# A change to a kernel

A Trainium2 kernel in Tile for eight cores. Each change is traced through the code before it is run; then its result is given, and at the end why.

## The inputs

From the reference program:

~~~python
D_MODEL = 1024
BATCH = 1
SEQ = 1024
DEPTH = 1
D_LRU = 1024
LRU_BLOCKS = 4
LRU_BLOCK_W = D_LRU // LRU_BLOCKS
CONV_W = 4
LRU_C = 8.0
D_HGRN = 1024
HGRN_EXPAND = 128
HGRN_HEADS = D_HGRN // HGRN_EXPAND
HGRN_DK = HGRN_EXPAND
HGRN_DV = D_HGRN // HGRN_HEADS
CHUNK = 64
D_MIX = D_LRU + D_HGRN
D_IN = 2 * D_LRU + 4 * D_HGRN
EPS = 1e-6
kernel_name = 'hymba_style_rglru_hgrn2_block'
_drawn_inputs = setup_float32
def setup_float32(seed: int = 0) -> dict:
    key = jax.random.key(0)
    ks = jax.random.split(key, 14)
    f32 = jnp.float32
    def nrm(k, shape, scale):
        return scale * jax.random.normal(k, shape, f32)
    x = nrm(ks[0], (BATCH, SEQ, D_MODEL), 1.0)
    pre_norm_w = 1.0 + nrm(ks[1], (DEPTH, D_MODEL), 0.05)
    w_in = nrm(ks[2], (DEPTH, D_MODEL, D_IN), D_MODEL ** -0.5)
    conv_w = nrm(ks[3], (DEPTH, CONV_W, D_LRU), CONV_W ** -0.5)
    conv_b = nrm(ks[4], (DEPTH, D_LRU), 0.01)
    lru_w_a = nrm(ks[5], (DEPTH, LRU_BLOCKS, LRU_BLOCK_W, LRU_BLOCK_W), LRU_BLOCK_W ** -0.5)
    lru_b_a = nrm(ks[6], (DEPTH, LRU_BLOCKS, LRU_BLOCK_W), 0.01)
    lru_w_x = nrm(ks[7], (DEPTH, LRU_BLOCKS, LRU_BLOCK_W, LRU_BLOCK_W), LRU_BLOCK_W ** -0.5)
    lru_b_x = nrm(ks[8], (DEPTH, LRU_BLOCKS, LRU_BLOCK_W), 0.01)
    a_pow_c = jax.random.uniform(ks[9], (DEPTH, D_LRU), f32, 0.9, 0.999)
    s = a_pow_c ** (1.0 / LRU_C)
    lru_lambda = jnp.log(s) - jnp.log1p(-s)
    hgrn_lb_logits = nrm(ks[10], (DEPTH + 1, D_HGRN), 0.1)
    hgrn_gnorm_w = 1.0 + nrm(ks[11], (DEPTH, D_HGRN), 0.05)
    w_out = nrm(ks[12], (DEPTH, D_MIX, D_MODEL), D_MIX ** -0.5)
    post_norm_w = 1.0 + nrm(ks[13], (DEPTH, D_MODEL), 0.05)
    return {'x': x, 'pre_norm_w': pre_norm_w, 'w_in': w_in, 'conv_w': conv_w, 'conv_b': conv_b,
            'lru_w_a': lru_w_a, 'lru_b_a': lru_b_a, 'lru_w_x': lru_w_x, 'lru_b_x': lru_b_x,
            'lru_lambda': lru_lambda, 'hgrn_lb_logits': hgrn_lb_logits, 'hgrn_gnorm_w': hgrn_gnorm_w,
            'w_out': w_out, 'post_norm_w': post_norm_w}
def setup_float32(seed=0):
    import zlib
    import numpy as np
    out = dict(_drawn_inputs(seed))
    spreads = {}
    factors = {'lru_b_a': 64.0, 'lru_b_x': 49.826, 'hgrn_lb_logits': 6.672}
    for name, (base, spread) in spreads.items():
        noise = np.random.default_rng([zlib.crc32(name.encode()), seed]).standard_normal(out[name].shape)
        drawn = base * np.exp(spread * noise) if base else spread * noise
        out[name] = jnp.asarray(drawn.astype(out[name].dtype))
    for name, factor in factors.items():
        out[name] = (out[name] * factor).astype(out[name].dtype)
    return out
def setup_inputs():
    return {k: jnp.asarray(v).astype(jnp.bfloat16) for k, v in setup_float32(0).items()}
~~~

## The kernel

This version passes the check below.

~~~python
import numpy as np
import concourse.bass as bass
from concourse import mybir
BF = mybir.dt.bfloat16
F32 = mybir.dt.float32
AF = mybir.ActivationFunctionType
OP = mybir.AluOpType
GROUPS = [list(range(8))]
EPS = 1e-6
NL = 6
def input_shard_spec():
    return {}
def _masks():
    s = np.arange(32)[:, None]
    t = np.arange(32)[None, :]
    m = np.zeros((128, NL, 32), np.float32)
    for lv in range(NL):
        if lv == 0:
            k = (s == t)
        else:
            h = 1 << (lv - 1)
            k = (s // (2 * h) == t // (2 * h)) & ((s // h) % 2 == 0) & ((t // h) % 2 == 1)
        m[:, lv, :] = np.tile(k.astype(np.float32), (4, 1))
    return m
def kernel(tc, ins, outs):
    nc = tc.nc
    out = outs[0]
    x = ins["x"]
    w_in = ins["w_in"]
    pid = nc.partition_id()
    par = pid % 2
    own = pid * 128
    prt = nc.s_assert_within((pid + 1 - par * 2) * 128, 0, 896)
    from contextlib import ExitStack
    with ExitStack() as st:
        cp = st.enter_context(tc.sbuf_pool(name="const", bufs=1))
        wp = st.enter_context(tc.sbuf_pool(name="work", bufs=2))
        cas = st.enter_context(tc.sbuf_pool(name="cas", bufs=2))
        pm = st.enter_context(tc.psum_pool(name="pm", bufs=3))
        psm = st.enter_context(tc.psum_pool(name="psm", bufs=1))
        pmi = st.enter_context(tc.psum_pool(name="pmi", bufs=3))
        xs = [cp.tile([128, 4, 1024], BF, name=f"xs{h}") for h in range(2)]
        for tt in range(8):
            nc.sync.dma_start(out=xs[tt // 4][:, tt % 4, :], in_=x[0, tt * 128:(tt + 1) * 128, :])
        pb = cp.tile([128, 24], BF, name="pb")
        ncg = nc.gpsimd
        ncg.dma_start(out=pb[:, 16:24], in_=ins["pre_norm_w"][0, :].rearrange("(t p) -> p t", p=128), allow_slow_non_contiguous=True)
        cw = ins["conv_w"][0, :, :].rearrange("k c -> c k")
        lbl = ins["hgrn_lb_logits"][:, :].rearrange("k c -> c k")
        ncg.dma_start(out=pb[:, 13:15], in_=lbl[bass.ds(own, 128), :], allow_slow_non_contiguous=True)
        def col(dst, ap, off):
            ncg.dma_start(out=pb[:, dst:dst + 1], in_=ap[bass.ds(off, 128)].unsqueeze(1), allow_slow_non_contiguous=True)
        col(12, ins["lru_lambda"][0, :], own)
        ncg.dma_start(out=pb[:, 0:4], in_=cw[bass.ds(own, 128), :], allow_slow_non_contiguous=True)
        ncg.dma_start(out=pb[:, 4:8], in_=cw[bass.ds(prt, 128), :], allow_slow_non_contiguous=True)
        col(8, ins["conv_b"][0, :], own)
        col(9, ins["conv_b"][0, :], prt)
        col(10, ins["lru_b_a"][0, :, :].flatten(), own)
        col(11, ins["lru_b_x"][0, :, :].flatten(), own)
        col(15, ins["hgrn_gnorm_w"][0, :], own)
        wi = w_in[0, :, :].rearrange("(t p) c -> p t c", p=128)
        goff = {"lx": own, "lp": prt, "gate": own + 1024, "q": own + 2048, "f": own + 3072, "v": own + 4096, "hg": own + 5120}
        wsb = {}
        for g in ["f", "q", "lx", "lp", "v", "gate", "hg"]:
            wsb[g] = cp.tile([128, 8, 128], BF, name="w_" + g)
            nc.scalar.dma_start(out=wsb[g][:], in_=wi[:, :, bass.ds(goff[g], 128)])
        wg = {}
        for g, nm in (("a", "lru_w_a"), ("x", "lru_w_x")):
            wg[g] = cp.tile([128, 2, 128], BF, name="wg_" + g)
            flat = ins[nm][0, :, :, :].rearrange("n h k -> (n h) k")
            nc.sync.dma_start(out=wg[g][:, 0, :], in_=flat[bass.ds(own, 128), bass.ds(par * 128, 128)])
            nc.sync.dma_start(out=wg[g][:, 1, :], in_=flat[bass.ds(prt, 128), bass.ds(par * 128, 128)])
        mtab = nc.inline_tensor(_masks(), name="mtab")
        mf = cp.tile([128, NL, 32], F32, name="mf")
        nc.sync.dma_start(out=mf[:], in_=mtab[:, :, :])
        mk = cp.tile([128, NL, 32], mybir.dt.int32, name="mk")
        nc.vector.tensor_copy(mk[:], mf[:])
        idt = nc.inline_tensor(np.eye(128, dtype=np.float32), name="idt")
        idf = cp.tile([128, 128], F32, name="idf")
        nc.sync.dma_start(out=idf[:], in_=idt[:, :])
        ident = cp.tile([128, 128], BF, name="ident")
        nc.vector.tensor_copy(ident[:], idf[:])
        pair = np.zeros((128, 128), np.float32)
        for i in range(128):
            for j in range(128):
                if i % 64 == j % 64:
                    pair[i, j] = 1.0 / 1024
        prt_t = nc.inline_tensor(pair, name="pairt")
        pairs = cp.tile([128, 128], F32, name="pairs")
        nc.sync.dma_start(out=pairs[:], in_=prt_t[:, :])
        ones = cp.tile([128, 128], BF, name="ones")
        nc.vector.memset(ones[:], 1.0 / 128)
        epsb = cp.tile([128, 2], F32, name="epsb")
        nc.vector.memset(epsb[:, 0:1], EPS)
        nc.vector.memset(epsb[:, 1:2], float(np.log(0.5)))
        tiny = cp.tile([128, 1], F32, name="tiny")
        nc.vector.memset(tiny[:], 1e-19)
        wo = cp.tile([128, 16, 1024], BF, name="wo")
        wov = ins["w_out"][0, :, :].rearrange("(t p) c -> p t c", p=128)
        for i in range(8):
            nc.sync.dma_start(out=wo[:, 2 * i:2 * i + 2, :], in_=wov[:, 2 * i:2 * i + 2, :])
        wpb = cp.tile([128, 512], BF, name="wpb")
        xr = cp.tile([128, 2, 512], BF, name="xr")
        for c in range(2):
            nc.sync.dma_start(out=wpb[64 * c:64 * c + 64, :], in_=ins["post_norm_w"][0:1, c * 512:(c + 1) * 512].to_broadcast([64, 512]))
            for h in range(2):
                nc.sync.dma_start(out=xr[64 * c:64 * c + 64, h, :], in_=x[0, bass.ds(pid * 64 + h * 512, 64), c * 512:(c + 1) * 512])
        pf = cp.tile([128, 24], F32, name="pf")
        nc.vector.tensor_copy(pf[:, 16:24], pb[:, 16:24])
        nc.vector.tensor_copy(pf[:, 0:16], pb[:, 0:16])
        dv = cp.tile([128, 12], F32, name="dv")
        sp = cp.tile([128, 1], F32, name="sp")
        nc.scalar.activation(sp[:], pf[:, 12:13], AF.Softplus, scale=-1.0)
        nc.vector.tensor_scalar(dv[:, 0:1], sp[:], -4.0, None, OP.mult)
        nc.vector.tensor_scalar(dv[:, 1:2], sp[:], 4.0, None, OP.mult)
        nc.vector.tensor_scalar(dv[:, 2:3], sp[:], -8.0, None, OP.mult)
        nc.vector.tensor_scalar(dv[:, 3:5], pf[:, 10:12], 0.5, None, OP.mult)
        ld = cp.tile([128, 2], F32, name="ld")
        nc.vector.tensor_tensor(ld[:, 0:1], pf[:, 13:14], pf[:, 14:15], OP.subtract)
        nc.scalar.activation(ld[:, 1:2], ld[:, 0:1], AF.Tanh, scale=0.5)
        nc.vector.tensor_scalar(dv[:, 5:6], ld[:, 1:2], 0.25, 0.75, OP.mult, OP.add)
        nc.vector.tensor_scalar(dv[:, 6:7], ld[:, 1:2], -0.25, 0.25, OP.mult, OP.add)
        nc.vector.tensor_scalar(dv[:, 7:8], ld[:, 1:2], 0.25, -0.25, OP.mult, OP.add)
        c1, nc1, c2, hba, hbx, fA, fB, nfB = (dv[:, i:i + 1] for i in range(8))
        uT = [cp.tile([128, 8, 512], BF, name=f"uT{h}") for h in range(2)]
        lxs = cp.tile([128, 1027], BF, name="lxs")
        lps = cp.tile([128, 1027], BF, name="lps")
        nc.gpsimd.memset(lxs[:, 0:3], 0.0)
        nc.gpsimd.memset(lps[:, 0:3], 0.0)
        hs = cp.tile([128, 1024], F32, name="hs")
        S = cp.tile([128, 128], F32, name="S")
        nc.gpsimd.memset(S[:], 0.0)
        sfull = [cp.tile([128, 4, 128], BF, name=f"sfull{h}") for h in range(2)]
        for h in range(2):
            nc.gpsimd.memset(sfull[h][:], 0.0)
        Y = [cp.tile([128, 8, 2, 64], BF, name=f"Y{h}") for h in range(2)]
        Yr = [cp.tile([128, 8, 2, 64], BF, name=f"Yr{h}") for h in range(2)]
        og = [cp.tile([128, 512], BF, name=f"og{h}") for h in range(2)]
        OG = [cp.tile([128, 8, 512], BF, name=f"OG{h}") for h in range(2)]
        def phase_a(h):
            ss = wp.tile([128, 4], F32, name="ss")
            junk = wp.tile([128, 1024], BF, name="junk")
            for t in range(4):
                nc.scalar.activation(junk[:], xs[h][:, t, :], AF.Square, accum_out=ss[:, t:t + 1])
            l = wp.tile([128, 4], F32, name="lnx")
            nc.scalar.activation(l[:], ss[:], AF.Ln, bias=epsb[:, 0:1], scale=1.0 / 1024)
            rs = wp.tile([128, 4], F32, name="rsx")
            nc.scalar.activation(rs[:], l[:], AF.Exp, scale=-0.5)
            dg = wp.tile([128, 4, 128], BF, name="dg")
            for t in range(4):
                nc.vector.tensor_scalar(dg[:, t, :], ident[:], rs[:, t:t + 1], None, OP.mult)
            for d in range(8):
                p = pm.tile([128, 512], F32, name="mm")
                for t in range(4):
                    nc.tensor.matmul(p[:, t * 128:(t + 1) * 128], lhsT=xs[h][:, t, d * 128:(d + 1) * 128], rhs=dg[:, t, :], start=True, stop=True)
                if d % 2 == 0:
                    nc.vector.tensor_scalar(uT[h][:, d, :], p[:], pf[:, 16 + d:17 + d], None, OP.mult)
                else:
                    nc.scalar.activation(uT[h][:, d, :], p[:], AF.Copy, scale=pf[:, 16 + d:17 + d])
        def proj(h, g):
            p = pm.tile([128, 512], F32, name="mm")
            for d in range(8):
                nc.tensor.matmul(p[:], lhsT=wsb[g][:, d, :], rhs=uT[h][:, d, :], start=(d == 0), stop=(d == 7))
            return p
        def half(h):
            sl = slice(h * 512, (h + 1) * 512)
            p = proj(h, "f")
            tf = wp.tile([128, 512], F32, name="tf")
            nc.scalar.activation(tf[:], p[:], AF.Tanh, scale=0.5)
            f = wp.tile([128, 512], F32, name="f")
            nc.vector.tensor_scalar(f[:], tf[:], fB, fA, OP.mult, OP.add)
            k0 = wp.tile([128, 512], BF, name="k0")
            nc.scalar.activation(k0[:], tf[:], AF.Identity, bias=fB, scale=nfB)
            p = proj(h, "q")
            q = wp.tile([128, 512], BF, name="q")
            nc.scalar.activation(q[:], p[:], AF.Silu)
            xcs = []
            for g, dst, ci in (("lx", lxs, 0), ("lp", lps, 1)):
                p = proj(h, g)
                nc.scalar.activation(dst[:, 3 + h * 512:3 + (h + 1) * 512], p[:], AF.Copy)
                acc = wp.tile([128, 512], F32, name="acc" + g)
                b = h * 512
                nc.vector.tensor_scalar(acc[:], dst[:, b:b + 512], pf[:, 4 * ci:4 * ci + 1], pf[:, 8 + ci:9 + ci], OP.mult, OP.add)
                for kk in (1, 2):
                    nc.vector.scalar_tensor_tensor(acc[:], dst[:, b + kk:b + kk + 512], pf[:, 4 * ci + kk:4 * ci + kk + 1], acc[:], OP.mult, OP.add)
                xc = wp.tile([128, 512], BF, name="xc" + g)
                nc.vector.scalar_tensor_tensor(xc[:], dst[:, b + 3:b + 515], pf[:, 4 * ci + 3:4 * ci + 4], acc[:], OP.mult, OP.add)
                xcs.append(xc)
            p = pm.tile([128, 512], F32, name="mm")
            for c in range(4):
                for d in range(8):
                    nc.tensor.matmul(p[:, c * 128:(c + 1) * 128], lhsT=uT[h][:, d, c * 128:(c + 1) * 128], rhs=wsb["v"][:, d, :], start=(d == 0), stop=(d == 7))
            v = wp.tile([128, 4, 128], BF, name="v")
            nc.scalar.activation(v[:].rearrange("p a b -> p (a b)"), p[:], AF.Copy)
            p = proj(h, "gate")
            gl = wp.tile([128, 512], BF, name="gl")
            nc.scalar.activation(gl[:], p[:], AF.Silu)
            p = proj(h, "hg")
            gh = wp.tile([128, 512], BF, name="gh")
            nc.scalar.activation(gh[:], p[:], AF.Silu)
            tr = []
            for g, b in (("a", hba), ("x", hbx)):
                p = pm.tile([128, 512], F32, name="mm")
                for j in range(2):
                    nc.tensor.matmul(p[:], lhsT=wg[g][:, j, :], rhs=xcs[j][:], start=(j == 0), stop=(j == 1))
                t_ = wp.tile([128, 512], F32, name="t" + g)
                nc.scalar.activation(t_[:], p[:], AF.Tanh, bias=b, scale=0.5)
                tr.append(t_)
            th = wp.tile([128, 512], F32, name="th")
            nc.scalar.activation(th[:], tr[0][:], AF.Tanh, bias=nc1, scale=nc1)
            Q = cas.tile([128, 512], BF, name="Q0")
            nc.vector.tensor_tensor(Q[:], q[:], f[:], OP.mult)
            K = k0
            T = f
            sd_ps = psm.tile([128, NL * 128], F32, name="sd")
            sdv = sd_ps[:].rearrange("p (l c t) -> p l c t", l=NL, c=4)
            for lv in range(NL):
                Kl = k0 if lv == 0 else K
                Ql = q if lv == 0 else Q
                for c in range(4):
                    for g in range(4):
                        o = c * 128 + g * 32
                        nc.tensor.matmul(sdv[32 * g:32 * g + 32, lv, c, :], lhsT=Kl[:, o:o + 32], rhs=Ql[:, o:o + 32], start=True, stop=True, tile_position=(0, 32 * g))
                if lv == 0:
                    continue
                Q, K, T = step(Q, K, T, lv - 1)
            rect = pmi.tile([128, 4, 32], F32, name="mi")
            for c in range(4):
                for g in (0, 2):
                    o = c * 128 + g * 32
                    nc.tensor.matmul(rect[32 * g:32 * g + 32, c, :], lhsT=K[:, o:o + 32], rhs=Q[:, o + 32:o + 64], start=True, stop=True, tile_position=(0, 32 * g))
            sf = sfull[h]
            nc.scalar.activation(sf[0:32, :, 32:64], rect[0:32, :, :], AF.Copy)
            nc.scalar.activation(sf[64:96, :, 96:128], rect[64:96, :, :], AF.Copy)
            Q, K, T = step(Q, K, T, 5)
            rect = pmi.tile([64, 4, 64], F32, name="mi")
            for c in range(4):
                o = c * 128
                nc.tensor.matmul(rect[:, c, :], lhsT=K[:, o:o + 64], rhs=Q[:, o + 64:o + 128], start=True, stop=True)
            nc.scalar.activation(sf[0:64, :, 64:128], rect[:, :, :], AF.Copy)
            Q, K, T = step(Q, K, T, 6)
            sdg = wp.tile([128, 4, 32], BF, name="sdg")
            nc.gpsimd.memset(sdg[:], 0.0)
            for lv in range(NL):
                nc.vector.copy_predicated(sdg[:], mk[:, lv, :].unsqueeze(1).to_broadcast([128, 4, 32]), sdv[:, lv, :, :])
            for g in range(4):
                nc.vector.tensor_copy(sf[32 * g:32 * g + 32, :, 32 * g:32 * g + 32], sdg[32 * g:32 * g + 32, :, :])
            kt_ps = pmi.tile([128, 4, 128], BF, name="mi")
            for c in range(4):
                nc.tensor.transpose(kt_ps[:, c, :], K[:, c * 128:(c + 1) * 128], ident[:])
            kt = wp.tile([128, 4, 128], BF, name="kt")
            nc.scalar.activation(kt[:], kt_ps[:], AF.Copy)
            kv = pmi.tile([128, 4, 128], F32, name="mi")
            for c in range(4):
                nc.tensor.matmul(kv[:, c, :], lhsT=kt[:, c, :], rhs=v[:, c, :], start=True, stop=True)
            sbf = wp.tile([128, 4, 128], BF, name="sbf")
            for c in range(4):
                nc.gpsimd.tensor_copy(sbf[:, c, :], S[:])
                nc.vector.scalar_tensor_tensor(S[:], S[:], T[:, c:c + 1], kv[:, c, :], OP.mult, OP.add)
            oT = pmi.tile([128, 512], F32, name="mi")
            for c in range(4):
                cs = slice(c * 128, (c + 1) * 128)
                nc.tensor.matmul(oT[:, cs], lhsT=v[:, c, :], rhs=sf[:, c, :], start=True, stop=False)
                nc.tensor.matmul(oT[:, cs], lhsT=sbf[:, c, :], rhs=Q[:, cs], start=False, stop=True)
            a = wp.tile([128, 512], F32, name="a")
            a2 = wp.tile([128, 512], F32, name="a2")
            nc.scalar.activation(a[:], tr[0][:], AF.Exp, bias=c1, scale=c1)
            nc.scalar.activation(a2[:], tr[0][:], AF.Exp, bias=c2, scale=c2)
            m = a2
            nc.vector.scalar_tensor_tensor(m[:], a2[:], 1.0, th[:], OP.add, OP.mult)
            lm = m
            nc.scalar.activation(lm[:], m[:], AF.Ln, bias=tiny[:])
            sq = m
            nc.scalar.activation(sq[:], lm[:], AF.Exp, bias=epsb[:, 1:2], scale=0.5)
            xi = wp.tile([128, 512], F32, name="xi")
            nc.vector.scalar_tensor_tensor(xi[:], tr[1][:], 1.0, xcs[0][:], OP.add, OP.mult)
            u = xi
            nc.gpsimd.tensor_tensor(u[:], xi[:], sq[:], OP.mult)
            nc.vector.tensor_tensor_scan(hs[:, sl], a[:], u[:], 0.0 if h == 0 else hs[:, 511:512], OP.mult, OP.add)
            nc.gpsimd.tensor_tensor(Y[h][:, :, 0, :], hs[:, sl].rearrange("p (s t) -> p s t", s=8), gl[:].rearrange("p (s t) -> p s t", s=8), OP.mult)
            osq = wp.tile([128, 512], BF, name="osq")
            nc.scalar.activation(osq[:], oT[:], AF.Square)
            ms = pmi.tile([128, 512], F32, name="mi")
            nc.tensor.matmul(ms[:], lhsT=ones[:], rhs=osq[:], start=True, stop=True)
            lo = wp.tile([128, 512], F32, name="lo")
            nc.scalar.activation(lo[:], ms[:], AF.Ln, bias=epsb[:, 0:1])
            ro = lo
            nc.scalar.activation(ro[:], lo[:], AF.Exp, scale=-0.5)
            on = osq
            nc.vector.tensor_tensor(on[:], oT[:], ro[:], OP.mult)
            nc.vector.scalar_tensor_tensor(Y[h][:, :, 1, :], on[:].rearrange("p (s t) -> p s t", s=8), pf[:, 15:16], gh[:].rearrange("p (s t) -> p s t", s=8), OP.mult, OP.mult)
        def step(Q, K, T, l):
            n = 1 << l
            nb = 512 // (2 * n)
            v4 = lambda a_: a_[:].rearrange("p (b two n) -> p b two n", two=2, n=n)
            Tv = T[:, 0:512 // n].rearrange("p (b two) -> p b two", two=2)
            Q2 = cas.tile([128, 512], BF, name="Qc")
            K2 = cas.tile([128, 512], BF, name="Kc")
            T2 = cas.tile([128, 256], F32, name="Tc")
            nc.vector.tensor_tensor(T2[:, 0:nb], Tv[:, :, 0], Tv[:, :, 1], OP.mult)
            nc.vector.tensor_tensor(v4(Q2)[:, :, 1, :], v4(Q)[:, :, 1, :], Tv[:, :, 0:1].to_broadcast([128, nb, n]), OP.mult)
            nc.vector.tensor_tensor(v4(K2)[:, :, 0, :], v4(K)[:, :, 0, :], Tv[:, :, 1:2].to_broadcast([128, nb, n]), OP.mult)
            nc.gpsimd.tensor_copy(v4(Q2)[:, :, 0, :], v4(Q)[:, :, 0, :])
            nc.gpsimd.tensor_copy(v4(K2)[:, :, 1, :], v4(K)[:, :, 1, :])
            return Q2, K2, T2
        def exchange(h):
            with tc.collective(replica_groups=GROUPS, shared_outs=[Yr[h][:]], sems=1) as cc:
                (recv,) = cc.sems
                inc = cc.remote_dma_broadcast_einops(Yr[h][:].rearrange("p r j t -> p r (j t)"), Y[h][:].rearrange("p s j t -> p s (j t)"), remote_sem=recv, rearrange="R p S f -> S p R f")
                cc.wait_inc(recv, inc, acquire=[Yr[h][:]])
        def outproj(h):
            yps = pm.tile([128, 512], F32, name="mm")
            n = 0
            for j in range(2):
                for r in range(8):
                    for c in range(2):
                        nc.tensor.matmul(yps[64 * c:64 * c + 64, :], lhsT=Yr[h][:, r, j, :], rhs=wo[:, j * 8 + r, c * 512:(c + 1) * 512], start=(n == 0), stop=(n == 15), tile_position=(0, 64 * c), skip_group_check=True)
                    n += 1
            ssy = wp.tile([128, 1], F32, name="ssy")
            junk = wp.tile([128, 1024], BF, name="junk")
            nc.scalar.activation(junk[:, 0:512], yps[:], AF.Square, accum_out=ssy[:])
            mp = pmi.tile([128, 1], F32, name="mi")
            nc.tensor.matmul(mp[:], lhsT=pairs[:], rhs=ssy[:], start=True, stop=True)
            ly = wp.tile([128, 2], F32, name="ly")
            nc.scalar.activation(ly[:, 0:1], mp[:], AF.Ln, bias=epsb[:, 0:1])
            nc.scalar.activation(ly[:, 1:2], ly[:, 0:1], AF.Exp, scale=-0.5)
            yn = wp.tile([128, 512], F32, name="yn")
            nc.vector.scalar_tensor_tensor(yn[:], yps[:], ly[:, 1:2], wpb[:], OP.mult, OP.mult)
            nc.vector.tensor_tensor(og[h][:], yn[:], xr[:, h, :], OP.add)
            with tc.collective(replica_groups=GROUPS, shared_outs=[OG[h][:]], sems=1) as cc:
                (recv,) = cc.sems
                inc = cc.remote_dma_broadcast_einops(OG[h][:], og[h][:], remote_sem=recv, repeat="R p f -> S p R f")
                cc.wait_inc(recv, inc, acquire=[OG[h][:]])
            for c in range(2):
                nc.sync.dma_start(out=out[0, h * 512:(h + 1) * 512, c * 512:(c + 1) * 512].rearrange("(r t) c -> t r c", r=8), in_=OG[h][64 * c:64 * c + 64, :, :])
        phase_a(0)
        half(0)
        exchange(0)
        phase_a(1)
        half(1)
        exchange(1)
        outproj(0)
        outproj(1)
~~~

## The check

Each version is built for the chip and then run in the instruction-level simulator with its race detector on. The run must end, and the outputs must be finite and agree with the reference within bounds. A version can fail by a data race, a semaphore race, a deadlock, NaN or inf, wrong values, a read of memory that it has not written, or a refusal by the build. The simulator fills memory that was never written with NaN and refuses most reads of bytes that still belong to an earlier tile. Tile gives a tile its slot at its first write; tiles of one tag take their slots in the order in which the code first writes them, while other ready work may be reordered; a deadlock over slots is found when the kernel is built.

## Change 1, to the kernel above

~~~diff
--- before.py
+++ after.py
@@ -9,7 +9,14 @@
 EPS = 1e-6
 NL = 6
 def input_shard_spec():
-    return {}
+    ax = ("core_a", "core_b", "hbm")
+    return {
+        "hgrn_lb_logits": (None, ax),
+        "lru_lambda": (None, ax),
+        "hgrn_gnorm_w": (None, ax),
+        "lru_b_a": (None, ("core_a", "core_b"), "hbm"),
+        "lru_b_x": (None, ("core_a", "core_b"), "hbm"),
+    }
 def _masks():
     s = np.arange(32)[:, None]
     t = np.arange(32)[None, :]
@@ -39,31 +46,38 @@
         pm = st.enter_context(tc.psum_pool(name="pm", bufs=3))
         psm = st.enter_context(tc.psum_pool(name="psm", bufs=1))
         pmi = st.enter_context(tc.psum_pool(name="pmi", bufs=3))
-        xs = [cp.tile([128, 4, 1024], BF, name=f"xs{h}") for h in range(2)]
-        for tt in range(8):
-            nc.sync.dma_start(out=xs[tt // 4][:, tt % 4, :], in_=x[0, tt * 128:(tt + 1) * 128, :])
-        pb = cp.tile([128, 24], BF, name="pb")
+        xa = cp.tile([128, 1024], BF, name="xa")
+        for h in range(2):
+            nc.sync.dma_start(out=xa[64 * h:64 * h + 64, :], in_=x[0, bass.ds(pid * 64 + h * 512, 64), :])
+        pb = cp.tile([128, 16], BF, name="pb")
         ncg = nc.gpsimd
-        ncg.dma_start(out=pb[:, 16:24], in_=ins["pre_norm_w"][0, :].rearrange("(t p) -> p t", p=128), allow_slow_non_contiguous=True)
+        idt = nc.inline_tensor(np.eye(128, dtype=np.float32), name="idt")
+        idf = cp.tile([128, 128], F32, name="idf")
+        nc.sync.dma_start(out=idf[:], in_=idt[:, :])
+        ident = cp.tile([128, 128], BF, name="ident")
+        nc.vector.tensor_copy(ident[:], idf[:])
+        prew = cp.tile([128, 1024], BF, name="prew")
+        nc.sync.dma_start(out=prew[:], in_=ins["pre_norm_w"][0:1, :].to_broadcast([128, 1024]))
+        ncg.dma_start(out=pb[:, 13:15], in_=ins["hgrn_lb_logits"][:, :].rearrange("k c -> c k"), allow_slow_non_contiguous=True)
+        def col(dst, ap):
+            ncg.dma_start(out=pb[:, dst:dst + 1], in_=ap.unsqueeze(1), allow_slow_non_contiguous=True)
+        col(12, ins["lru_lambda"][0, :])
         cw = ins["conv_w"][0, :, :].rearrange("k c -> c k")
-        lbl = ins["hgrn_lb_logits"][:, :].rearrange("k c -> c k")
-        ncg.dma_start(out=pb[:, 13:15], in_=lbl[bass.ds(own, 128), :], allow_slow_non_contiguous=True)
-        def col(dst, ap, off):
-            ncg.dma_start(out=pb[:, dst:dst + 1], in_=ap[bass.ds(off, 128)].unsqueeze(1), allow_slow_non_contiguous=True)
-        col(12, ins["lru_lambda"][0, :], own)
         ncg.dma_start(out=pb[:, 0:4], in_=cw[bass.ds(own, 128), :], allow_slow_non_contiguous=True)
         ncg.dma_start(out=pb[:, 4:8], in_=cw[bass.ds(prt, 128), :], allow_slow_non_contiguous=True)
-        col(8, ins["conv_b"][0, :], own)
-        col(9, ins["conv_b"][0, :], prt)
-        col(10, ins["lru_b_a"][0, :, :].flatten(), own)
-        col(11, ins["lru_b_x"][0, :, :].flatten(), own)
-        col(15, ins["hgrn_gnorm_w"][0, :], own)
+        col(8, ins["conv_b"][0, bass.ds(own, 128)])
+        col(9, ins["conv_b"][0, bass.ds(prt, 128)])
+        col(10, ins["lru_b_a"][0, :, :].flatten())
+        col(11, ins["lru_b_x"][0, :, :].flatten())
+        col(15, ins["hgrn_gnorm_w"][0, :])
         wi = w_in[0, :, :].rearrange("(t p) c -> p t c", p=128)
         goff = {"lx": own, "lp": prt, "gate": own + 1024, "q": own + 2048, "f": own + 3072, "v": own + 4096, "hg": own + 5120}
         wsb = {}
-        for g in ["f", "q", "lx", "lp", "v", "gate", "hg"]:
+        def load_w(g):
             wsb[g] = cp.tile([128, 8, 128], BF, name="w_" + g)
             nc.scalar.dma_start(out=wsb[g][:], in_=wi[:, :, bass.ds(goff[g], 128)])
+        for g in ["f", "q", "lx", "lp", "v", "gate", "hg"]:
+            load_w(g)
         wg = {}
         for g, nm in (("a", "lru_w_a"), ("x", "lru_w_x")):
             wg[g] = cp.tile([128, 2, 128], BF, name="wg_" + g)
@@ -75,11 +89,6 @@
         nc.sync.dma_start(out=mf[:], in_=mtab[:, :, :])
         mk = cp.tile([128, NL, 32], mybir.dt.int32, name="mk")
         nc.vector.tensor_copy(mk[:], mf[:])
-        idt = nc.inline_tensor(np.eye(128, dtype=np.float32), name="idt")
-        idf = cp.tile([128, 128], F32, name="idf")
-        nc.sync.dma_start(out=idf[:], in_=idt[:, :])
-        ident = cp.tile([128, 128], BF, name="ident")
-        nc.vector.tensor_copy(ident[:], idf[:])
         pair = np.zeros((128, 128), np.float32)
         for i in range(128):
             for j in range(128):
@@ -105,24 +114,15 @@
             nc.sync.dma_start(out=wpb[64 * c:64 * c + 64, :], in_=ins["post_norm_w"][0:1, c * 512:(c + 1) * 512].to_broadcast([64, 512]))
             for h in range(2):
                 nc.sync.dma_start(out=xr[64 * c:64 * c + 64, h, :], in_=x[0, bass.ds(pid * 64 + h * 512, 64), c * 512:(c + 1) * 512])
-        pf = cp.tile([128, 24], F32, name="pf")
-        nc.vector.tensor_copy(pf[:, 16:24], pb[:, 16:24])
-        nc.vector.tensor_copy(pf[:, 0:16], pb[:, 0:16])
-        dv = cp.tile([128, 12], F32, name="dv")
-        sp = cp.tile([128, 1], F32, name="sp")
-        nc.scalar.activation(sp[:], pf[:, 12:13], AF.Softplus, scale=-1.0)
-        nc.vector.tensor_scalar(dv[:, 0:1], sp[:], -4.0, None, OP.mult)
-        nc.vector.tensor_scalar(dv[:, 1:2], sp[:], 4.0, None, OP.mult)
-        nc.vector.tensor_scalar(dv[:, 2:3], sp[:], -8.0, None, OP.mult)
-        nc.vector.tensor_scalar(dv[:, 3:5], pf[:, 10:12], 0.5, None, OP.mult)
-        ld = cp.tile([128, 2], F32, name="ld")
-        nc.vector.tensor_tensor(ld[:, 0:1], pf[:, 13:14], pf[:, 14:15], OP.subtract)
-        nc.scalar.activation(ld[:, 1:2], ld[:, 0:1], AF.Tanh, scale=0.5)
-        nc.vector.tensor_scalar(dv[:, 5:6], ld[:, 1:2], 0.25, 0.75, OP.mult, OP.add)
-        nc.vector.tensor_scalar(dv[:, 6:7], ld[:, 1:2], -0.25, 0.25, OP.mult, OP.add)
-        nc.vector.tensor_scalar(dv[:, 7:8], ld[:, 1:2], 0.25, -0.25, OP.mult, OP.add)
-        c1, nc1, c2, hba, hbx, fA, fB, nfB = (dv[:, i:i + 1] for i in range(8))
-        uT = [cp.tile([128, 8, 512], BF, name=f"uT{h}") for h in range(2)]
+        pf = cp.tile([128, 16], F32, name="pf")
+        last = [None]
+        def chain(i):
+            if last[0] is not None:
+                tc.add_manual_dep(i.ins, last[0].ins.name, mybir.DependencyInfo(mybir.DependencyClass.NoSync, mybir.DependencyReason.DATA), reason="act order")
+            last[0] = i
+            return i
+        uT = [cp.tile([128, 8, 8, 64], BF, name=f"uT{h}") for h in range(2)]
+        ug = cp.tile([128, 2, 8, 64], BF, name="ug")
         lxs = cp.tile([128, 1027], BF, name="lxs")
         lps = cp.tile([128, 1027], BF, name="lps")
         nc.gpsimd.memset(lxs[:, 0:3], 0.0)
@@ -137,43 +137,54 @@
         Yr = [cp.tile([128, 8, 2, 64], BF, name=f"Yr{h}") for h in range(2)]
         og = [cp.tile([128, 512], BF, name=f"og{h}") for h in range(2)]
         OG = [cp.tile([128, 8, 512], BF, name=f"OG{h}") for h in range(2)]
-        def phase_a(h):
-            ss = wp.tile([128, 4], F32, name="ss")
+        def phase_a():
+            ss = wp.tile([128, 2], F32, name="ss")
             junk = wp.tile([128, 1024], BF, name="junk")
-            for t in range(4):
-                nc.scalar.activation(junk[:], xs[h][:, t, :], AF.Square, accum_out=ss[:, t:t + 1])
-            l = wp.tile([128, 4], F32, name="lnx")
-            nc.scalar.activation(l[:], ss[:], AF.Ln, bias=epsb[:, 0:1], scale=1.0 / 1024)
-            rs = wp.tile([128, 4], F32, name="rsx")
-            nc.scalar.activation(rs[:], l[:], AF.Exp, scale=-0.5)
-            dg = wp.tile([128, 4, 128], BF, name="dg")
-            for t in range(4):
-                nc.vector.tensor_scalar(dg[:, t, :], ident[:], rs[:, t:t + 1], None, OP.mult)
-            for d in range(8):
-                p = pm.tile([128, 512], F32, name="mm")
-                for t in range(4):
-                    nc.tensor.matmul(p[:, t * 128:(t + 1) * 128], lhsT=xs[h][:, t, d * 128:(d + 1) * 128], rhs=dg[:, t, :], start=True, stop=True)
-                if d % 2 == 0:
-                    nc.vector.tensor_scalar(uT[h][:, d, :], p[:], pf[:, 16 + d:17 + d], None, OP.mult)
-                else:
-                    nc.scalar.activation(uT[h][:, d, :], p[:], AF.Copy, scale=pf[:, 16 + d:17 + d])
+            nc.scalar.activation(junk[:, 0:512], xa[:, 0:512], AF.Square, accum_out=ss[:, 0:1])
+            nc.vector.scalar_tensor_tensor(junk[:, 512:1024], xa[:, 512:1024], 1.0, xa[:, 512:1024], OP.mult, OP.mult, accum_out=ss[:, 1:2])
+            st_ = wp.tile([128, 1], F32, name="st_")
+            nc.vector.tensor_tensor(st_[:], ss[:, 0:1], ss[:, 1:2], OP.add)
+            l = wp.tile([128, 2], F32, name="lnx")
+            chain(nc.scalar.preload_act_table_set("natural_log_exp_and_others"))
+            chain(nc.scalar.activation(l[:, 0:1], st_[:], AF.Ln, bias=epsb[:, 0:1], scale=1.0 / 1024))
+            chain(nc.scalar.activation(l[:, 1:2], l[:, 0:1], AF.Exp, scale=-0.5))
+            un = wp.tile([128, 1024], BF, name="un")
+            for hf in range(2):
+                cs = slice(hf * 512, (hf + 1) * 512)
+                nc.vector.scalar_tensor_tensor(un[:, cs], xa[:, cs], l[:, 1:2], prew[:, cs], OP.mult, OP.mult)
+                p = pm.tile([128, 4, 2, 64], BF, name="mm")
+                for dd in range(4):
+                    d = hf * 4 + dd
+                    nc.tensor.transpose(p[:, dd, :, :].rearrange("p h t -> p (h t)"), un[:, d * 128:(d + 1) * 128], ident[:])
+                for h in range(2):
+                    if h == 0:
+                        nc.vector.tensor_copy(ug[:, h, hf * 4:hf * 4 + 4, :], p[:, :, h, :])
+                    else:
+                        nc.scalar.activation(ug[:, h, hf * 4:hf * 4 + 4, :], p[:, :, h, :], AF.Copy)
+            for h in range(2):
+                with tc.collective(replica_groups=GROUPS, shared_outs=[uT[h][:]], sems=1) as cc:
+                    (recv,) = cc.sems
+                    inc = cc.remote_dma_broadcast_einops(uT[h][:].rearrange("p r d t -> p r (d t)"), ug[:, h, :, :].rearrange("p d t -> p (d t)"), remote_sem=recv, repeat="R p f -> S p R f")
+                    cc.wait_inc(recv, inc, acquire=[uT[h][:]])
         def proj(h, g):
             p = pm.tile([128, 512], F32, name="mm")
             for d in range(8):
-                nc.tensor.matmul(p[:], lhsT=wsb[g][:, d, :], rhs=uT[h][:, d, :], start=(d == 0), stop=(d == 7))
+                nc.tensor.matmul(p[:], lhsT=wsb[g][:, d, :], rhs=uT[h][:, :, d, :], start=(d == 0), stop=(d == 7))
             return p
-        def half(h):
-            sl = slice(h * 512, (h + 1) * 512)
+        H = [dict() for _ in range(2)]
+        def s_fq(h):
             p = proj(h, "f")
             tf = wp.tile([128, 512], F32, name="tf")
-            nc.scalar.activation(tf[:], p[:], AF.Tanh, scale=0.5)
+            chain(nc.scalar.activation(tf[:], p[:], AF.Tanh, scale=0.5))
             f = wp.tile([128, 512], F32, name="f")
             nc.vector.tensor_scalar(f[:], tf[:], fB, fA, OP.mult, OP.add)
             k0 = wp.tile([128, 512], BF, name="k0")
             nc.scalar.activation(k0[:], tf[:], AF.Identity, bias=fB, scale=nfB)
             p = proj(h, "q")
             q = wp.tile([128, 512], BF, name="q")
-            nc.scalar.activation(q[:], p[:], AF.Silu)
+            chain(nc.scalar.activation(q[:], p[:], AF.Silu))
+            H[h].update(f=f, k0=k0, q=q)
+        def s_conv(h):
             xcs = []
             for g, dst, ci in (("lx", lxs, 0), ("lp", lps, 1)):
                 p = proj(h, g)
@@ -186,28 +197,39 @@
                 xc = wp.tile([128, 512], BF, name="xc" + g)
                 nc.vector.scalar_tensor_tensor(xc[:], dst[:, b + 3:b + 515], pf[:, 4 * ci + 3:4 * ci + 4], acc[:], OP.mult, OP.add)
                 xcs.append(xc)
+            H[h].update(xcs=xcs)
+        def s_v(h):
             p = pm.tile([128, 512], F32, name="mm")
             for c in range(4):
                 for d in range(8):
-                    nc.tensor.matmul(p[:, c * 128:(c + 1) * 128], lhsT=uT[h][:, d, c * 128:(c + 1) * 128], rhs=wsb["v"][:, d, :], start=(d == 0), stop=(d == 7))
+                    for g in range(2):
+                        nc.tensor.matmul(p[64 * g:64 * g + 64, c * 128:(c + 1) * 128], lhsT=uT[h][:, 2 * c + g, d, :], rhs=wsb["v"][:, d, :], start=(d == 0), stop=(d == 7), tile_position=(0, 64 * g), skip_group_check=True)
             v = wp.tile([128, 4, 128], BF, name="v")
             nc.scalar.activation(v[:].rearrange("p a b -> p (a b)"), p[:], AF.Copy)
+            H[h].update(v=v)
+        def s_gate(h):
             p = proj(h, "gate")
             gl = wp.tile([128, 512], BF, name="gl")
-            nc.scalar.activation(gl[:], p[:], AF.Silu)
+            chain(nc.scalar.activation(gl[:], p[:], AF.Silu))
             p = proj(h, "hg")
             gh = wp.tile([128, 512], BF, name="gh")
-            nc.scalar.activation(gh[:], p[:], AF.Silu)
+            chain(nc.scalar.activation(gh[:], p[:], AF.Silu))
+            H[h].update(gl=gl, gh=gh)
+        def s_ri(h):
+            xcs = H[h]['xcs']
             tr = []
             for g, b in (("a", hba), ("x", hbx)):
                 p = pm.tile([128, 512], F32, name="mm")
                 for j in range(2):
                     nc.tensor.matmul(p[:], lhsT=wg[g][:, j, :], rhs=xcs[j][:], start=(j == 0), stop=(j == 1))
                 t_ = wp.tile([128, 512], F32, name="t" + g)
-                nc.scalar.activation(t_[:], p[:], AF.Tanh, bias=b, scale=0.5)
+                chain(nc.scalar.activation(t_[:], p[:], AF.Tanh, bias=b, scale=0.5))
                 tr.append(t_)
             th = wp.tile([128, 512], F32, name="th")
-            nc.scalar.activation(th[:], tr[0][:], AF.Tanh, bias=nc1, scale=nc1)
+            chain(nc.scalar.activation(th[:], tr[0][:], AF.Tanh, bias=nc1, scale=nc1))
+            H[h].update(tr=tr, th=th)
+        def s_cas(h):
+            k0, q, f = H[h]['k0'], H[h]['q'], H[h]['f']
             Q = cas.tile([128, 512], BF, name="Q0")
             nc.vector.tensor_tensor(Q[:], q[:], f[:], OP.mult)
             K = k0
@@ -245,6 +267,9 @@
                 nc.vector.copy_predicated(sdg[:], mk[:, lv, :].unsqueeze(1).to_broadcast([128, 4, 32]), sdv[:, lv, :, :])
             for g in range(4):
                 nc.vector.tensor_copy(sf[32 * g:32 * g + 32, :, 32 * g:32 * g + 32], sdg[32 * g:32 * g + 32, :, :])
+            H[h].update(Q=Q, K=K, T=T, sf=sf)
+        def s_out(h):
+            Q, K, T, sf, v = (H[h][n_] for n_ in ('Q', 'K', 'T', 'sf', 'v'))
             kt_ps = pmi.tile([128, 4, 128], BF, name="mi")
             for c in range(4):
                 nc.tensor.transpose(kt_ps[:, c, :], K[:, c * 128:(c + 1) * 128], ident[:])
@@ -262,30 +287,37 @@
                 cs = slice(c * 128, (c + 1) * 128)
                 nc.tensor.matmul(oT[:, cs], lhsT=v[:, c, :], rhs=sf[:, c, :], start=True, stop=False)
                 nc.tensor.matmul(oT[:, cs], lhsT=sbf[:, c, :], rhs=Q[:, cs], start=False, stop=True)
+            H[h].update(oT=oT)
+        def s_lru(h):
+            sl = slice(h * 512, (h + 1) * 512)
+            tr, th, xcs, gl = (H[h][n_] for n_ in ('tr', 'th', 'xcs', 'gl'))
+            chain(nc.scalar.preload_act_table_set('natural_log_exp_and_others'))
             a = wp.tile([128, 512], F32, name="a")
             a2 = wp.tile([128, 512], F32, name="a2")
-            nc.scalar.activation(a[:], tr[0][:], AF.Exp, bias=c1, scale=c1)
-            nc.scalar.activation(a2[:], tr[0][:], AF.Exp, bias=c2, scale=c2)
+            chain(nc.scalar.activation(a[:], tr[0][:], AF.Exp, bias=c1, scale=c1))
+            chain(nc.scalar.activation(a2[:], tr[0][:], AF.Exp, bias=c2, scale=c2))
             m = a2
             nc.vector.scalar_tensor_tensor(m[:], a2[:], 1.0, th[:], OP.add, OP.mult)
             lm = m
-            nc.scalar.activation(lm[:], m[:], AF.Ln, bias=tiny[:])
+            chain(nc.scalar.activation(lm[:], m[:], AF.Ln, bias=tiny[:]))
             sq = m
-            nc.scalar.activation(sq[:], lm[:], AF.Exp, bias=epsb[:, 1:2], scale=0.5)
+            chain(nc.scalar.activation(sq[:], lm[:], AF.Exp, bias=epsb[:, 1:2], scale=0.5))
             xi = wp.tile([128, 512], F32, name="xi")
             nc.vector.scalar_tensor_tensor(xi[:], tr[1][:], 1.0, xcs[0][:], OP.add, OP.mult)
             u = xi
             nc.gpsimd.tensor_tensor(u[:], xi[:], sq[:], OP.mult)
             nc.vector.tensor_tensor_scan(hs[:, sl], a[:], u[:], 0.0 if h == 0 else hs[:, 511:512], OP.mult, OP.add)
             nc.gpsimd.tensor_tensor(Y[h][:, :, 0, :], hs[:, sl].rearrange("p (s t) -> p s t", s=8), gl[:].rearrange("p (s t) -> p s t", s=8), OP.mult)
+        def s_norm(h):
+            oT, gh = H[h]['oT'], H[h]['gh']
             osq = wp.tile([128, 512], BF, name="osq")
             nc.scalar.activation(osq[:], oT[:], AF.Square)
             ms = pmi.tile([128, 512], F32, name="mi")
             nc.tensor.matmul(ms[:], lhsT=ones[:], rhs=osq[:], start=True, stop=True)
             lo = wp.tile([128, 512], F32, name="lo")
-            nc.scalar.activation(lo[:], ms[:], AF.Ln, bias=epsb[:, 0:1])
+            chain(nc.scalar.activation(lo[:], ms[:], AF.Ln, bias=epsb[:, 0:1]))
             ro = lo
-            nc.scalar.activation(ro[:], lo[:], AF.Exp, scale=-0.5)
+            chain(nc.scalar.activation(ro[:], lo[:], AF.Exp, scale=-0.5))
             on = osq
             nc.vector.tensor_tensor(on[:], oT[:], ro[:], OP.mult)
             nc.vector.scalar_tensor_tensor(Y[h][:, :, 1, :], on[:].rearrange("p (s t) -> p s t", s=8), pf[:, 15:16], gh[:].rearrange("p (s t) -> p s t", s=8), OP.mult, OP.mult)
@@ -322,8 +354,8 @@
             mp = pmi.tile([128, 1], F32, name="mi")
             nc.tensor.matmul(mp[:], lhsT=pairs[:], rhs=ssy[:], start=True, stop=True)
             ly = wp.tile([128, 2], F32, name="ly")
-            nc.scalar.activation(ly[:, 0:1], mp[:], AF.Ln, bias=epsb[:, 0:1])
-            nc.scalar.activation(ly[:, 1:2], ly[:, 0:1], AF.Exp, scale=-0.5)
+            chain(nc.scalar.activation(ly[:, 0:1], mp[:], AF.Ln, bias=epsb[:, 0:1]))
+            chain(nc.scalar.activation(ly[:, 1:2], ly[:, 0:1], AF.Exp, scale=-0.5))
             yn = wp.tile([128, 512], F32, name="yn")
             nc.vector.scalar_tensor_tensor(yn[:], yps[:], ly[:, 1:2], wpb[:], OP.mult, OP.mult)
             nc.vector.tensor_tensor(og[h][:], yn[:], xr[:, h, :], OP.add)
@@ -333,11 +365,41 @@
                 cc.wait_inc(recv, inc, acquire=[OG[h][:]])
             for c in range(2):
                 nc.sync.dma_start(out=out[0, h * 512:(h + 1) * 512, c * 512:(c + 1) * 512].rearrange("(r t) c -> t r c", r=8), in_=OG[h][64 * c:64 * c + 64, :, :])
-        phase_a(0)
-        half(0)
+        phase_a()
+        nc.vector.tensor_copy(pf[:, 0:16], pb[:, 0:16])
+        dv = cp.tile([128, 12], F32, name="dv")
+        sp = cp.tile([128, 1], F32, name="sp")
+        chain(nc.scalar.activation(sp[:], pf[:, 12:13], AF.Softplus, scale=-1.0))
+        nc.vector.tensor_scalar(dv[:, 0:1], sp[:], -4.0, None, OP.mult)
+        nc.vector.tensor_scalar(dv[:, 1:2], sp[:], 4.0, None, OP.mult)
+        nc.vector.tensor_scalar(dv[:, 2:3], sp[:], -8.0, None, OP.mult)
+        nc.vector.tensor_scalar(dv[:, 3:5], pf[:, 10:12], 0.5, None, OP.mult)
+        ld = cp.tile([128, 2], F32, name="ld")
+        nc.vector.tensor_tensor(ld[:, 0:1], pf[:, 13:14], pf[:, 14:15], OP.subtract)
+        chain(nc.scalar.activation(ld[:, 1:2], ld[:, 0:1], AF.Tanh, scale=0.5))
+        nc.vector.tensor_scalar(dv[:, 5:6], ld[:, 1:2], 0.25, 0.75, OP.mult, OP.add)
+        nc.vector.tensor_scalar(dv[:, 6:7], ld[:, 1:2], -0.25, 0.25, OP.mult, OP.add)
+        nc.vector.tensor_scalar(dv[:, 7:8], ld[:, 1:2], 0.25, -0.25, OP.mult, OP.add)
+        c1, nc1, c2, hba, hbx, fA, fB, nfB = (dv[:, i:i + 1] for i in range(8))
+        s_fq(0)
+        s_conv(0)
+        s_v(0)
+        s_ri(0)
+        s_gate(0)
+        s_cas(0)
+        s_fq(1)
+        s_conv(1)
+        s_v(1)
+        s_lru(0)
+        s_out(0)
+        s_norm(0)
         exchange(0)
-        phase_a(1)
-        half(1)
+        s_ri(1)
+        s_gate(1)
+        s_cas(1)
+        s_out(1)
+        s_lru(1)
+        s_norm(1)
         exchange(1)
         outproj(0)
         outproj(1)
~~~

### Trace

1. The hunks, in order.
   - `input_shard_spec` shards five small inputs over ("core_a", "core_b", "hbm").
   - `xs` (two tiles of 8 KiB per partition) gives way to `xa` [128,1024]; `pb` shrinks to 16 columns; `idf`/`ident` move up; `prew` is new; `col` loses its offset.
   - The weight load becomes `load_w`, with the same order.
   - `pf` shrinks to 16; `chain` adds NoSync edges; `uT` becomes [128,8,8,64]; `ug` is new.
   - `phase_a` normalises 128 tokens, transposes through tag `mm`, and broadcasts in two collectives.
   - `proj` reads `uT[h][:, :, d, :]`.
   - `half` is cut into `s_*` functions that pass tiles through `H`; `s_v` splits into column tiles.
   - The bottom computes `pf`/`dv` late and interleaves the halves.

2. Do the sharded shapes match the DMAs? `hgrn_lb_logits` is (2,1024), cut by eight to (2,128); the rearrange gives [128,2] into `pb[:, 13:15]`. `lru_b_a` is (1,4,256): four blocks over core_a×core_b and 256 over hbm give (1,1,128), which flattens to 128. With hbm fastest, core pid holds block pid//2 and half pid%2, which is flat offset pid*128, the old `own`. The (None, ax) tensors land on pid*128 under the same order. The mapping from axes to pid is not printed; the two forms agree with each other and with `par = pid % 2`.

3. Is every column of `pb` written before `nc.vector.tensor_copy(pf[:, 0:16], pb[:, 0:16])`? The writes are 0:4, 4:8, 8, 9, 10, 11, 12, 13:15 and 15. That covers all 16. The old columns 16:24 lose their reader as well, because `prew` now carries the norm weight.

4. Rows of `xa`: partition 64h+t holds token h*512+pid*64+t. For pid=7, h=1 the start is 960 and the end 1024, in bounds. Both halves are filled, so all 128 partitions are written.

5. Sum of squares: ACT fills `ss[:, 0:1]` and VectorE `ss[:, 1:2]`, both fp32, through disjoint halves of `junk`. The VectorE form is `scalar_tensor_tensor(..., OP.mult, OP.mult, accum_out=...)`. Does the accumulator add or reuse the multiply? The printed lines and the Trainium skill do not settle this builder's convention. It remains a risk. The scale 1/1024 suits a sum over both halves.

6. Transposes: `p` is BF [128,4,2,64], 1024 bytes, inside one bank. Four transposes write 128 bf16 each at byte offsets 0, 256, 512 and 768. Could packed bf16 output land wrongly? The Trainium skill's PSUM page says a 2-byte transpose writes whole 4-byte words and each element keeps its address for unit step, even run length and 4-byte starts; these runs satisfy that. Input, identity and output are all BF.

7. Evacuation: VectorE takes h=0 and ACT h=1 from the same bank. Both are reads of one tile on different engines, which would be a collision if simultaneous; Tile serialises same-bank pairs of engines within a tensor. `p[:, :, h, :]` is [128,4,64], equal to `ug[:, h, hf*4:hf*4+4, :]`. At hf=0 d runs 0..3, at hf=1 4..7, so `ug` is full before either broadcast.

8. The broadcast: source [128,512] from `ug[:, h, :, :]`, destination [128,8,512] from `uT[h]`. This is the shape of the `OG[h]`/`og[h]` call with the same `repeat`. Each collective has its own `recv` and its own `uT[h]`, and `acquire=[uT[h][:]]` covers the only remotely written tile. The matmul readers of `uT[h]` follow the acquire. `uT[h]` is written once, so no later arrival can overwrite a slot in use.

9. Token order in `proj`: `uT[h][:, :, d, :]` has 8×64 = 512 columns, token r*64+t, the old order. Weight chunk d pairs with channels d*128+p on both sides. The output is written as a flat 512 columns; the element counts agree, and a builder test of equal rank could object. No such test is printed.

10. `s_v`: token (2c+g)*64+t goes to partition 64g+t of block c, as before. With two groups open in one bank, does a `start` erase the other? g=0 writes quadrants 0–1 and g=1 quadrants 2–3, and the PSUM page makes the clear per bank × quadrant. For c=0, d runs 0..7 for both before c=1 starts, so a later clear meets finished data that is not added to again. The pair differs in column tile, not row tile, and that page permits column tiles in one bank on disjoint partitions. `tile_position=(0, 64 * g)` matches output starts 0 and 64.

11. Names: `c1` … `nfB` are assigned after the function definitions but before `s_fq(0)` is called, so the closures resolve. `phase_a` needs `epsb`, `ident`, `prew` and `xa`, all written earlier. Each `H[h]` key is set before use: `s_lru(0)` needs tr, th, xcs, gl from `s_ri(0)`, `s_conv(0)`, `s_gate(0)`; `s_norm(0)` needs oT and gh.

12. Do slots close a cycle with the interleave? `s_fq(1)`, `s_conv(1)` and `s_v(1)` precede `s_lru(0)`; their tags `f`, `k0`, `q`, `xclx`, `v` have two slots, one per half. The cascade's final Q, K, T of half 0 are read in `s_out(0)`, ahead of `s_cas(1)`, so the two `Qc`/`Kc`/`Tc` slots recycle. `sd` has one slot, and the half 0 `copy_predicated` reads precede `s_cas(1)`.

13. PSUM `mi`, three slots: rect, rect, kt, kv, oT, ms for half 0, then the same for half 1, then `mp` in each `outproj`. `oT` of half 0 takes the fifth turn and `ms` the sixth; `ms` needs only kt or an older tile freed. Banks are 3+2+3 = 8, unchanged. `mm` tiles are each evacuated within their own stage.

14. Does `chain` add a cycle? Each new item takes an edge to the previous one in trace order: Exp of `phase_a`, Softplus, Tanh, half 0 items, `s_fq(1)`, `s_lru(0)`, `s_norm(0)`, and so on. Every data dependency and slot release also points backwards in that order, so the edges cannot close a loop. The argument order, current instruction then earlier name, reads as "current depends on earlier".

15. Carried state: `S` updates run `s_out(0)` then `s_out(1)`; `hs[:, 511:512]` is written in `s_lru(0)` before `s_lru(1)`. `lxs` columns 512:515 for half 1 come from half 0's copy. Tile tracks these accesses, and the order is the original one.

16. Space: `xs` frees 16 KiB and `dg` 2 KiB, while `xa`, `prew`, `ug` and two `un` slots add 10 KiB. The net is a reduction.

17. Weighing: no printed line yields a certain fault. The riskiest new access is the two-group accumulation in `s_v`, closed by `tile_position=(0, 64 * g)` and disjoint quadrants. Residual doubts are the accumulator convention, the axis-to-pid mapping and the 3-D moving operand. The forecast is a pass.

Verdict before the run: it passes the check (chance of passing: 77 in 100).

### Result

The version passed the check.

## Why change 1 passed

A near version was refused by the build:

~~~text
AssertionError: matmul: the stationary operand (lhsT) lowers to [[4096, 128], [512, 2], [1, 64]], which must be a [K, M] pattern with exactly one free dimension (got 3 dims including the partition dim); slice or rearrange lhsT so its free dims merge (the compiler back end: "RHS AP can only have one free dimension")
~~~

From that version to this one:

~~~diff
--- before.py
+++ after.py
@@ -203,5 +203,6 @@
             for c in range(4):
                 for d in range(8):
-                    nc.tensor.matmul(p[:, c * 128:(c + 1) * 128], lhsT=uT[h][:, 2 * c:2 * c + 2, d, :], rhs=wsb["v"][:, d, :], start=(d == 0), stop=(d == 7))
+                    for g in range(2):
+                        nc.tensor.matmul(p[64 * g:64 * g + 64, c * 128:(c + 1) * 128], lhsT=uT[h][:, 2 * c + g, d, :], rhs=wsb["v"][:, d, :], start=(d == 0), stop=(d == 7), tile_position=(0, 64 * g), skip_group_check=True)
             v = wp.tile([128, 4, 128], BF, name="v")
             nc.scalar.activation(v[:].rearrange("p a b -> p (a b)"), p[:], AF.Copy)
~~~

The place most likely to break was `s_v`. After the change `uT[h]` is [128,8,8,64], so 128 consecutive tokens of one channel chunk d lie in two runs of 64, 512 elements apart. The near version passed `uT[h][:, 2 * c:2 * c + 2, d, :]` as `lhsT`; the message prints it as `[[4096, 128], [512, 2], [1, 64]]` and states the rule: the stationary operand must be a [K, M] pattern with exactly one free dimension.

This version slices one run, `uT[h][:, 2 * c + g, d, :]`, 64 contiguous elements, and puts each run's result at `p[64 * g:64 * g + 64, ...]` with `tile_position=(0, 64 * g)`. `proj` reads `uT[h][:, :, d, :]` as `rhs`, the moving operand, and the build accepted that pattern.

The split opens two accumulation groups in one bank. The PSUM page makes a `start` clear bits per bank and 32-partition quadrant; g=0 owns partitions 0–63 and g=1 owns 64–127, so neither clears the other. Within one half, the next block c writes other columns after the eight-step sum of the previous block is finished.

On a chip. No chip run of this version is shown, and a pass in the simulator leaves that open.

The trace in hindsight. Step 10 closes the two-group accumulation correctly, but it does not reach the rule that refused the near version. The trace never asked why the operand was split; the one-free-dimension rule for `lhsT` is absent, and step 9 considered only the moving operand.

Step 14 asserts "Every data dependency and slot release also points backwards in that order" without tracing a release. The printed code bears it out: in each tag, the accesses to a tile are written before the first write of the tile that needs its slot, and an ACT instruction left out of the chain adds no edge. Step 12 is true for the tags it names, "the two `Qc`/`Kc`/`Tc` slots recycle" included, but it lists few tags and so is not a full proof.

Step 2 rested on an unprinted axis mapping, step 5 on an unprinted accumulator convention. The pass settles both in the simulator, along with step 9's rank doubt.

To carry over. When a layout change splits an axis that a matmul uses as its stationary operand, check that each `lhsT` slice still has one free dimension; if it is split over column tiles, check that the groups occupy different 32-partition quadrants of the bank.
